# A change to a kernel

A Trainium2 kernel in Tile for eight cores. Each change is traced through the code before it is run; then its result is given, and at the end why.

## The inputs

From the reference program:

~~~python
D_MODEL = 1024
BATCH = 1
SEQ = 256
DEPTH = 2
HEAD_DIM = 64
D_MIX = D_MODEL
GROUP_W = D_MIX // 4
N_HEADS_A = GROUP_W // HEAD_DIM
N_HEADS_B = GROUP_W // HEAD_DIM
N_GROUPS_C = 4
N_GROUPS_D = 4
MOBA_BLOCK = 256
MOBA_TOPK = 3
QBLOCK = 128
ROPE_THETA = 500000.0
ROPE_DIM = HEAD_DIM // 4
SGU_CHUNK = 128
POOL_WINDOWS = (2, 4, 8, 16)
D_FF = 2816
CONV_WIDTH = 3
DN_ALPHA = (2 * DEPTH) ** 0.25
DN_BETA = (8 * DEPTH) ** -0.25
LN_EPS = 1e-5
IN_SIZES = (GROUP_W, GROUP_W, GROUP_W, GROUP_W, GROUP_W, GROUP_W, N_HEADS_B, GROUP_W, GROUP_W, GROUP_W)
IN_SPLITS = tuple(int(s) for s in np.cumsum(IN_SIZES)[:-1])
N_IN = int(sum(IN_SIZES))
kernel_name = "hybrid_moba_fox_sgu_pool_block"
_drawn_inputs = setup_float32
def setup_float32(seed: int = 0) -> dict:
    key = jax.random.key(0)
    ks = jax.random.split(key, 20)
    L = DEPTH
    nrm = jax.random.normal
    f32 = jnp.float32
    ch = GROUP_W // N_GROUPS_D
    return {
        'x': nrm(ks[0], (BATCH, SEQ, D_MODEL), f32),
        'w_in': nrm(ks[1], (L, D_MODEL, N_IN), f32) * D_MODEL ** -0.5,
        'b_forget': 3.0 + 0.1 * nrm(ks[2], (L, N_HEADS_B), f32),
        'sgu_ln_g': 1.0 + 0.05 * nrm(ks[3], (L, GROUP_W), f32),
        'sgu_ln_b': 0.02 * nrm(ks[4], (L, GROUP_W), f32),
        'sgu_w': nrm(ks[5], (L, N_GROUPS_C, SGU_CHUNK, SGU_CHUNK), f32) * SGU_CHUNK ** -0.5,
        'sgu_b': 1.0 + 0.1 * nrm(ks[6], (L, N_GROUPS_C, SGU_CHUNK), f32),
        'pool_w': nrm(ks[7], (L, N_GROUPS_D, ch, ch), f32) * ch ** -0.5,
        'pool_scale': 1.0 + 0.1 * nrm(ks[8], (L, GROUP_W), f32),
        'w_o': nrm(ks[9], (L, D_MIX, D_MODEL), f32) * D_MIX ** -0.5 * DN_BETA,
        'ln1_g': 1.0 + 0.05 * nrm(ks[10], (L, D_MODEL), f32),
        'ln1_b': 0.02 * nrm(ks[11], (L, D_MODEL), f32),
        'w_up': nrm(ks[12], (L, D_MODEL, 2 * D_FF), f32) * D_MODEL ** -0.5,
        'conv_w': nrm(ks[13], (L, CONV_WIDTH, 2 * D_FF), f32) * CONV_WIDTH ** -0.5,
        'conv_b': 0.02 * nrm(ks[14], (L, 2 * D_FF), f32),
        'w_down': nrm(ks[15], (L, D_FF, D_MODEL), f32) * D_FF ** -0.5 * DN_BETA,
        'ln2_g': 1.0 + 0.05 * nrm(ks[16], (L, D_MODEL), f32),
        'ln2_b': 0.02 * nrm(ks[17], (L, D_MODEL), f32),
    }
def setup_float32(seed=0):
    import zlib
    import numpy as np
    out = dict(_drawn_inputs(seed))
    spreads = {}
    factors = {'b_forget': 64.0,
     'sgu_ln_g': 8.0,
     'sgu_ln_b': 33.377,
     'sgu_b': 3.328,
     'pool_scale': 2.709,
     'conv_b': 6.606}
    for name, (base, spread) in spreads.items():
        noise = np.random.default_rng([zlib.crc32(name.encode()), seed]).standard_normal(out[name].shape)
        drawn = base * np.exp(spread * noise) if base else spread * noise
        out[name] = __import__('jax').numpy.asarray(drawn.astype(out[name].dtype))
    for name, factor in factors.items():
        out[name] = (out[name] * factor).astype(out[name].dtype)
    return out
def setup_inputs():
    return {k: jnp.asarray(v).astype(jnp.bfloat16) for k, v in setup_float32(0).items()}
~~~

## The kernel

This version passes the check below. Parts that the changes do not touch are left out, as marked.

~~~python
import numpy as np
import ml_dtypes
import concourse.bass as bass
from concourse import mybir
BF = mybir.dt.bfloat16
F32 = mybir.dt.float32
ACT = mybir.ActivationFunctionType
ALU = mybir.AluOpType
AX = mybir.AxisListType
CORES = ("core_a", "core_b", "hbm")
GROUPS = [list(range(8))]
ALPHA = float(4 ** 0.25)
# ... lines 13 to 18 stand in the diff
def input_shard_spec():
    return {
        "w_o": (None, None, CORES),
        "w_down": (None, None, CORES),
    }
def _constants():
# ... lines 25 to 30 left out
    pools, rows = [], []
# ... lines 32 to 35 left out
    for c in range(8):
# ... lines 37 to 39 left out
        pools.append(np.concatenate([band[:128], band[128:, 128:]], axis=1))
# ... lines 41 to 48 left out
        cs = np.concatenate([cc, ss], axis=1)
        cs = np.stack([cs * 0.125, cs], axis=1)
        cs = cs.reshape(2, 128, 64).transpose(1, 0, 2).reshape(128, 128)
        ex = np.tile(np.array([[flag, -0.5, 0.125, 1.0]], np.float32), (128, 1))
        rows.append(np.concatenate([cs, ex], axis=1))
    return shared, np.stack(pools).astype(bf), np.stack(rows).astype(np.float32)
def kernel(tc, ins, outs):
    nc = tc.nc
    out = outs[0]
    V, S, T, P = nc.vector, nc.scalar, nc.tensor, nc.gpsimd
    shared_np, pool_np, core_np = _constants()
    shared_d = nc.inline_tensor(shared_np, name="c_shared")
    pool_d = nc.inline_tensor(pool_np, name="c_pool")
    core_d = nc.inline_tensor(core_np, name="c_core")
    with (
# ... lines 64 to 67 left out
        tc.psum_pool(name="pbig", bufs=4) as pb,
        tc.psum_pool(name="ptr", bufs=2) as pt,
        tc.psum_pool(name="psm", bufs=1) as psm,
        tc.psum_pool(name="pdm", bufs=1) as pdm,
    ):
# ... lines 73 to 78 left out
        bufs = yT + z1 + z2 + aT[0] + aT[1] + sr
        with tc.manual_schedule(), tc.collective(replica_groups=GROUPS, shared_outs=[b[:] for b in bufs], sems=32) as cc:
            ld = nc.sync.dma_start
            la = nc.scalar.dma_start
            def after(dma, target, why="order"):
                tc.add_manual_dep(
                    dma.ins,
                    target.ins.name,
                    mybir.DependencyInfo(mybir.DependencyClass.Sync, mybir.DependencyReason.DATA),
                    reason=why,
                )
            apid = nc.scalar.partition_id()
# ... lines 91 to 93 left out
            ld(out=x_nat[:, 0], in_=ins["x"][0, 0:128])
            ld(out=idt[:], in_=shared_d[:, 0:128])
            ld(out=x_nat[:, 1], in_=ins["x"][0, 128:256])
            ident = idt[:]
            pid = nc.sync.partition_id()
# ... lines 99 to 105 stand in the diff
                    T.matmul(dm[:], lhsT=warm_t[:, 0:128], rhs=warm_t[:], start=True, stop=True)
            c32 = pid * 32
            grp = pid // 2
            qoff = pid * 64 + (pid // 4) * 512
            hb = pid % 4
            W = [wp.tile([128, 8, NW], BF, name=f"w_in{l}") for l in range(2)]
# ... lines 112 to 133 stand in the diff
                wo = ins["w_o"][l]
                return [
                    ld(out=w[0:64], in_=wo[0:512].rearrange("(r p) n -> p r n", p=64)),
                    ld(out=w[64:96], in_=wo[512:768].rearrange("(r p) n -> p r n", p=32)),
                    ld(out=w[96:128], in_=wo[768:1024].rearrange("(r p) n -> p r n", p=32)),
                ]
            def load_up(l):
                w = Wu[l]
                wu = ins["w_up"][l].rearrange("(r p) n -> p r n", p=128)
                return [
                    ld(out=w[:, q : q + 4, g * CH : (g + 1) * CH], in_=wu[:, q : q + 4, bass.ds(pid * CH + g * 2816, CH)])
                    for g in range(2)
                    for q in (0, 4)
                ]
            def load_down(l):
                w = Wd[l]
                wd = ins["w_down"][l].rearrange("(r c) n -> c r n", c=CH)
                return [ld(out=w[0:n, :, j], in_=wd[128 * j : 128 * j + n]) for j, n in enumerate(JW)]
# ... lines 152 to 159 stand in the diff
            flag = core[:, 128:129]
            mhalf = core[:, 129:130]
            qsc = core[:, 130:132]
            cr = cp.tile([8, 2, CH], BF, name="cr")
            vr = cp.tile([64, 128], BF, name="vr")
# ... lines 165 to 169 left out
            sh = cp.tile([128, 512], BF, name="sh")
            mask = sh[:, 0:128]
            U2 = sh[:, 128:384]
            upper = sh[:, 384:512]
# ... lines 174 to 179 left out
            agrp = apid // 2
            la(out=bsr[:], in_=ins["sgu_b"][:, bass.ds(agrp, 1)].rearrange("l g t -> g l t"))
            la(
                out=pw[:],
                in_=ins["pool_w"].rearrange("l g c d -> c l g d")[:, :, bass.ds(agrp, 1), bass.ds((apid % 2) * 32, 32)].rearrange("c l g d -> c l (g d)"),
            )
            la(out=psh[:], in_=ins["pool_scale"][:, bass.ds(apid * 32, 32)].rearrange("l c -> c l"))
            for k, o, n in (("conv_w", 0, 6), ("conv_b", 6, 2)):
                src = ins[k].rearrange("l t c -> (l t) c") if n == 6 else ins[k]
# ... lines 189 to 200 stand in the diff
                sem_i[0] += 1
                inc = cc.remote_dma_broadcast_einops(dst, src, remote_sem=s, repeat=pat)
                cc.wait_inc(s, inc, acquire=[dst])
            ones = cp.tile([128, 32], BF, name="ones")
            P.memset(ones[:], 1.0)
# ... lines 206 to 208 left out
            warm(11)
            xT = cp.tile([128, 8, 256], BF, name="xT")
            for i in range(2):
                p = pt.tile([128, 8, 128], BF, tag="tr", name="xtp")
# ... lines 213 to 215 left out
                warm(1)
            V.tensor_copy(out=bfb[:], in_=bfh[:])
            warm(4)
            xa = [cp.tile([128, 256], BF, name=f"xa{n}") for n in range(4)]
            VT = cp.tile([128, 64], BF, name="VT")
            own = cp.tile([128, 4, 2], F32, name="own")
            owna = cp.tile([128, 4, 2], F32, name="owna")
            CV = cp.tile([128, 3, 16], F32, name="CV")
# ... lines 224 to 230 stand in the diff
                V.tensor_tensor(out=wT[:], in0=sgt["p"][:], in1=upper.unsqueeze(1).to_broadcast([128, 2, 128]), op=ALU.mult)
            def prep_vt():
                sgt["v"] = pt.tile([128, 64], BF, tag="tr", name="vtp")
                T.transpose(sgt["v"][:], vr[:], ident[0:64, 0:64])
            def prep_conv():
                p = sgt["c"] = pb.tile([128, 512], F32, tag="big", name="cvp")[:, 0:24].bitcast(BF).rearrange("p (j n) -> p j n", j=3)
# ... lines 237 to 239 left out
            def prep():
                V.tensor_scalar(out=xa[0][:].unsqueeze(1), in0=xT[:, bass.ds(vpid, 1)], scalar1=ALPHA, scalar2=None, op0=ALU.mult)
                V.tensor_copy(out=own[:].unsqueeze(3), in_=VT[:].rearrange("p (n l r) -> p n l r", n=4, l=2)[:, :, :, bass.ds(vpid, 1)])
                mark = V.tensor_scalar(out=owna[:], in0=own[:], scalar1=ALPHA, scalar2=None, op0=ALU.mult)
                V.tensor_copy(out=CV[:, 0:2], in_=sgt["c"][:, 0:2])
                V.tensor_copy(out=CV[0:96, 2], in_=sgt["c"][0:96, 2])
# ... lines 246 to 251 left out
            def make_diag(l, js, e):
                res = []
                for j, g in sorted(PE_CONV):
                    for t in range(3):
# ... lines 256 to 259 left out
                        if e is S:
                            res.append(S.activation(out=d[0:n, 0:n], in_=ident[0:n, 0:n], func=ACT.Copy, scale=conv_p(j, g, l, t)))
                        else:
                            res.append(V.tensor_scalar(out=d[0:n, 0:n], in0=ident[0:n, 0:n], scalar1=conv_p(j, g, l, t), scalar2=None, op0=ALU.mult))
                        dg[l, j, g, t] = d
                return res
            fill = []
            def filler(n):
                for _ in range(n):
                    if fill:
                        fill.pop(0)()
                    else:
                        warm(1)
            def flush():
                while fill:
                    fill.pop(0)()
            def srow_part(o, w, a, n, base, l, late=False):
                gb = VT[:, base : base + 32].rearrange("p (t l r) -> p t l r", t=2, l=2)
                hold = {}
                def evac():
                    S.copy(out=o[:, a : a + n], in_=hold["p"][:])
                def step(r):
                    def go():
                        if r == 0:
                            hold["p"] = pb.tile([2, n], F32, tag="big", name="srp")
                        T.matmul(hold["p"][:], lhsT=gb[:, :, l, r], rhs=w[:, r, a : a + n], start=(r == 0), stop=(r == 7))
                        if r == 7 and not late:
                            evac()
                    return go
                fill.extend(step(r) for r in range(8))
                return evac
# ... lines 291 to 326 left out
                    stp = psm.tile([128, 2, 3], F32, tag="sm", name="stp")
# ... lines 328 to 336 left out
            def stats(n):
# ... lines 338 to 345 left out
                rs = kp.tile([128, 2], F32, name="rs")
                S.activation(out=rs[:], in_=lv[:], func=ACT.Exp, scale=-0.5)
                sb = kp.tile([128, 2, 6], BF, name="sb")
                S.activation(out=sb[:, :, 1], in_=lv[:], func=ACT.Exp, scale=0.5)
                V.tensor_copy(out=sb[:, :, 0], in_=red[:, :, 0])
                V.tensor_copy(out=sb[:, :, 2], in_=rs[:])
                V.tensor_tensor(out=sb[:, :, 4], in0=red[:, :, 0], in1=rs[:], op=ALU.mult)
                V.tensor_tensor(out=sb[:, :, 3], in0=rs[:], in1=sb[:, :, 2], op=ALU.subtract)
                return rs, sb
            def rows(sb, on_act):
                p = pt.tile([2, 256], F32, tag="tr", name="rowp")
                for i in range(2):
                    T.matmul(p[:, i * 128 : (i + 1) * 128], lhsT=sb[:, i, 0:2], rhs=ident, start=True, stop=True)
                o = kp.tile([2, 256], BF, name="rows")
                (S.copy if on_act else V.tensor_copy)(out=o[:], in_=p[:])
                return o
            def bcast_r(sb, on_act):
                p = psm.tile([128, 256], F32, tag="sm", name="bcp")
                for i in range(2):
                    h = slice(i * 128, (i + 1) * 128)
                    for q in range(2):
                        T.matmul(p[:, h], lhsT=sb[:, i, 2 + q : 3 + q].to_broadcast([128, 128]), rhs=ident, start=(q == 0), stop=(q == 1))
                rb = kp.tile([128, 256], F32, name="rb")
                (S.copy if on_act else V.tensor_copy)(out=rb[:], in_=p[:])
                return rb
            def bcast_m(sb):
                p = pt.tile([128, 256], F32, tag="tr", name="bcm")
                for i in range(2):
                    T.matmul(p[:, i * 128 : (i + 1) * 128], lhsT=sb[:, i, 4:5].to_broadcast([128, 128]), rhs=ident, start=True, stop=True)
                nb = kp.tile([128, 256], F32, name="nb")
                S.copy(out=nb[:], in_=p[:])
                return nb
            def residual(n, l, rb, nb, e=P):
                t = kp.tile([128, 256], F32, name="xt1")
                e.tensor_tensor(out=t[:], in0=zc[n][:], in1=rb[:], op=ALU.mult)
                t2 = kp.tile([128, 256], F32, name="xt2")
                e.tensor_tensor(out=t2[:], in0=t[:], in1=nb[:], op=ALU.add)
                gi = 0 if n % 2 == 0 else 2
                e.tensor_scalar(out=xa[n + 1][:], in0=t2[:], scalar1=owna[:, gi, l : l + 1], scalar2=owna[:, gi + 1, l : l + 1], op0=ALU.mult, op1=ALU.add)
            late = {}
            sIn = cp.tile([2, NW], BF, name="sIn")
            sU = [cp.tile([2, 2 * CH], BF, name=f"sU{l}") for l in range(2)]
# ... lines 388 to 395 stand in the diff
                f = kp.tile([128, 2], F32, name="f")
                vdb = kp.tile([128, 2, 128], BF, name="vdb")
                qkb = kp.tile([128, 2, 2, 64], BF, name="qkb")
                qkT = kp.tile([64, 2, 256], BF, name="qkT")
                bs = kp.tile([128, 2, 6], F32, name="bs")
# ... lines 401 to 411 left out
                def zmm(t, i, o, a, b, rr=range(8)):
                    for r in rr:
                        mm = T.matmul(t[i][:, o : o + b - a], lhsT=xin[:, r, half[i]], rhs=w[:, r, a:b], start=(r == 0), stop=(r == 7 and l == 0))
                    return mm
                def zcorr(t, i, o, a, b):
# ... lines 417 to 424 stand in the diff
                    V.scalar_tensor_tensor(out=lf[:], in0=f[:], scalar=0.0, in1=lg[:], op0=ALU.min, op1=ALU.subtract)
                    V.tensor_scalar(out=lh[:, 0], in0=lf[:], scalar1=flag, scalar2=None, op0=ALU.mult)
                    if p is not None:
                        qk_evac(0, p)
                    V.scalar_tensor_tensor(out=lh[:, 1], in0=lf[:], scalar=flag, in1=lh[:, 0], op0=ALU.mult, op1=ALU.subtract)
# ... lines 430 to 437 stand in the diff
                    for i in range(2):
                        V.bn_aggr(out=mv[:, i], in_=bs[:, i])
                    V.tensor_scalar(out=ve[:], in0=mv[:, :, 1], scalar1=EPS, scalar2=None, op0=ALU.add)
                    P.tensor_tensor(out=rv[:], in0=ve[:], in1=mhalf.to_broadcast([128, 2]), op=ALU.pow)
                def gate_norm2():
                    own_c = bass.ds((gpid % 2) * 32, 32)
                    for i in range(2):
                        P.tensor_scalar(out=vh[:, i], in0=gt[:, i, own_c], scalar1=mv[:, i, 0:1], scalar2=rv[:, i : i + 1], op0=ALU.subtract, op1=ALU.mult)
# ... lines 446 to 452 stand in the diff
                    V.tensor_tensor(out=t2[:, :, 0:8], in0=qk[:, :, 8:16], in1=cst[:, i, :, 16:24], op=ALU.mult)
                    V.tensor_tensor(out=t2[:, :, 8:16], in0=qk[:, :, 0:8], in1=cst[:, i, :, 24:32], op=ALU.mult)
                    V.tensor_tensor(out=qkb[:, i, :, 16:64], in0=qk[:, :, 16:64], in1=qk_s[i].unsqueeze(2).to_broadcast([128, 2, 48]), op=ALU.mult)
                    V.tensor_tensor(out=qkb[:, i, :, 0:16], in0=t1[:], in1=t2[:], op=ALU.add)
                def qk_trans(i):
                    qkp = pt.tile([64, 2, 128], BF, tag="tr", name="qkp")
                    for h in range(2):
                        T.transpose(qkp[:, h], qkb[:, i, h], ident)
                    return qkp
                def qk_evac(i, qkp, eng=V.tensor_copy):
                    eng(out=qkT[:, :, half[i]], in_=qkp[:])
                def vd(i):
                    src = za[i][:, NC : NC + 128]
                    if l:
                        V.tensor_scalar(out=vdb[:, i], in0=src, scalar1=r1[i], scalar2=None, op0=ALU.mult)
                    else:
                        S.copy(out=vdb[:, i], in_=src)
                cst, qk_s, r1 = cs, [qsc, qsc], [1.0, 1.0]
                uT = kp.tile([32, 256], BF, name="uT")
# ... lines 472 to 474 left out
                sm = kp.tile([128, 2], F32, name="sm")
                yd = kp.tile([32, 256], BF, name="yd")
                yc = kp.tile([32, 256], BF, name="yc")
                rc = kp.tile([128, 2], F32, name="rc")
                prT = kp.tile([128, 384], BF, name="prT")
                ya = kp.tile([64, 256], BF, name="ya")
                rng = ((0, 128), (128, 384))
                ps = {}
                def u_trans():
                    ps["u"] = psm.tile([32, 2, 128], BF, tag="sm", name="up_")
                    for i in range(2):
                        T.transpose(ps["u"][:, i], gt[:, i, 64:96], ident)
                def u_evac():
                    S.copy(out=uT[:], in_=ps["u"][:].rearrange("p a b -> p (a b)"))
                def score_tiles():
                    ps[1] = pb.tile([128, 512], F32, tag="big", name="S1")[:, 0:256]
                    ps[0] = pb.tile([128, 512], F32, tag="big", name="S0")[:, 0:128]
                def bias1():
                    S1 = ps[1]
                    T.matmul(S1, lhsT=lh[:, 0, 0:1].to_broadcast([128, 128]), rhs=U2, start=True, stop=False)
                    T.matmul(S1, lhsT=lh[:, 1, 0:1].to_broadcast([128, 128]), rhs=U2, start=False, stop=False)
                    T.matmul(S1[:, 128:256], lhsT=ident, rhs=mask, start=False, stop=False)
                    for n in range(2):
                        T.matmul(S1[:, 128:256], lhsT=lh[:, n, 1:2].to_broadcast([128, 128]), rhs=U2[:, 0:128], start=False, stop=False)
                def bias0():
                    S0 = ps[0]
                    T.matmul(S0, lhsT=ident, rhs=mask, start=True, stop=False)
                    for n in range(2):
                        T.matmul(S0, lhsT=lh[:, n, 0:1].to_broadcast([128, 128]), rhs=U2[:, 0:128], start=False, stop=False)
                def qk(i):
                    n = 128 * (i + 1)
                    T.matmul(ps[i], lhsT=qkT[:, 0, half[i]], rhs=qkT[:, 1, 0:n], start=False, stop=True)
                def rmax(i):
                    V.tensor_reduce(out=nm[:, i : i + 1], in_=ps[i], axis=AX.X, op=ALU.max, negate=True)
                def expo(i):
                    a, b = rng[i]
                    S.activation(out=pr[:, a:b], in_=ps[i], func=ACT.Exp, bias=nm[:, i : i + 1], scale=1.0, accum_out=sm[:, i : i + 1])
                def norm(i):
                    a, b = rng[i]
                    V.reciprocal(out=rc[:, i : i + 1], in_=sm[:, i : i + 1])
                    V.tensor_scalar(out=pr[:, a:b], in0=pr[:, a:b], scalar1=rc[:, i : i + 1], scalar2=None, op0=ALU.mult)
                def ptrans_t(i):
                    a, b = rng[i]
                    pp = ps["p", i] = pt.tile([128, 256], BF, tag="tr", name="pp")
                    for q in range(i + 1):
                        T.transpose(pp[:, 128 * q : 128 * q + 128], pr[:, a + 128 * q : a + 128 * q + 128], ident)
                def ptrans_v(i):
                    a, b = rng[i]
                    V.tensor_copy(out=prT[:, a:b], in_=ps["p", i][:, 0 : b - a])
                def attend(i):
                    a, b = rng[i]
# ... lines 526 to 540 stand in the diff
                def gate_mm():
                    mp = ps["m"] = psm.tile([32, 2, 128], F32, tag="sm", name="mp")
                    T.matmul(mp[:], lhsT=ones[0:1, 0:32], rhs=bsr[:, l].unsqueeze(1).to_broadcast([1, 2, 128]), start=True, stop=False)
# ... lines 544 to 554 stand in the diff
                    zmm(zb, 1, 0, NA, NW)
                    flush()
                if l == 0:
                    gelu()
                    warm(3)
                    u_trans()
                    warm(5)
                    gate_bn(0)
                    gate_bn(1)
                    gate_ag()
                    gate_norm2()
                    forget_a()
                    u_evac()
                    for i in range(2):
                        zmm(zb, i, 0, NA, NW)
                    rope(0)
                    forget_b()
                    prep_vt()
                    qkp = [qk_trans(0)]
                    qk_evac(0, qkp[0], S.copy)
                    S.copy(out=VT[:], in_=sgt["v"][:])
                    rope(1)
                    zmm(za, 0, NC, NC, NA)
                    vd(0)
                    qkp.append(qk_trans(1))
                    qk_evac(1, qkp[1])
                    score_tiles()
                    prep_sgu()
                    prep_sgu_v()
                    bias1()
                    bias0()
                    qk(1)
                    qk(0)
                    gate_mm()
                    zmm(za, 1, NC, NC, NA)
                    srow_part(sU[0], Wu[0], 0, CH, 0, 0)
                    srow_part(sU[0], Wu[0], CH, CH, 0, 0)
                else:
                    after(load_up(1)[0], mms[0])
                    load_o(1)
                    rs, sb = stats(1)
                    late["sIn"]()
                    mrow = rows(sb, False)
                    rb1 = bcast_r(sb, True)
                    nb1 = bcast_m(sb)
                    residual(1, 0, rb1, nb1)
                    zmm(za, 0, 0, 0, NA, range(2))
                    for i in range(2):
                        zcorr(zb, i, 0, NA, NW)
                    zmm(za, 0, 0, 0, NA, range(2, 8))
                    rqk = kp.tile([128, 2, 2], F32, name="rqk")
                    V.tensor_tensor(out=rqk[:], in0=rs[:].unsqueeze(2).to_broadcast([128, 2, 2]), in1=qsc.unsqueeze(1).to_broadcast([128, 2, 2]), op=ALU.mult)
                    csr = kp.tile([128, 2, 2, 32], F32, name="csr")
                    V.tensor_tensor(out=csr[:], in0=cs, in1=rs[:].unsqueeze(2).unsqueeze(3).to_broadcast([128, 2, 2, 32]), op=ALU.mult)
# ... lines 609 to 679 stand in the diff
                if l == 0:
                    prep()
                    after(load_in(1, (1, 2), nc.sync, pid)[0], make_diag(0, (0, 1), V)[2])
                    filler(8)
                    make_diag(0, (2,), S)
                zps = [pb.tile([128, 512], F32, tag="big", name="zo")[:, 0:128] for i in range(2)]
                def mm(i):
                    for r in range(8):
                        T.matmul(zps[i], lhsT=Wo[l][:, r], rhs=yT[l][:, r, half[i]], start=(r == 0), stop=False)
                    T.matmul(zps[i], lhsT=ident, rhs=xa[2 * l][:, half[i]], start=False, stop=True)
                post(zps, 2 * l, l, z1[l], mm, (1, 0), (5, 0))
                filler(1)
            def ffn(l):
                zin = z1[l]
                wu = Wu[l]
                hp = [pb.tile([128, 2, 256], F32, tag="big", name=f"hp{j}") for j in range(2)]
                hp2 = [pb.tile([128, 512], F32, tag="big", name=f"hp2{i}")[:, 0:256].rearrange("p (g t) -> p g t", g=2) for i in range(2)]
                ac = [kp.tile([128, 256], BF, name=f"ac{j}") for j in range(3)]
                hs = [[kp.tile([128, 256], BF, name=f"hs{g}") for g in range(2)] for j in range(3)]
                def up(j, g, r, h):
                    o = slice(g * CH + 128 * j, g * CH + 128 * j + JW[j])
# ... lines 701 to 704 left out
                def corr(j, i=None):
                    for g in range(2):
                        o = slice(g * CH + 128 * j, g * CH + 128 * j + JW[j])
                        if j == 2:
                            T.matmul(hp2[i][0 : JW[j], g], lhsT=sU[l][:, o], rhs=mrow[:, half[i]], start=False, stop=(g == 1))
                        else:
                            T.matmul(hp[j][0 : JW[j], g], lhsT=sU[l][:, o], rhs=mrow[:], start=False, stop=(g == 1))
                def scale(j, a, b):
                    n = JW[j]
                    for g in (1, 0):
                        src = hp2[a // 128][0:n, g] if j == 2 else hp[j][0:n, g, a:b]
                        V.tensor_tensor(out=hs[j][g][0:n, a:b], in0=src, in1=rb[0:n, a:b], op=ALU.mult)
                def conv(j, g, a, b):
                    n = JW[j]
                    t = hs[j][g]
                    if (j, g) in PE_CONV:
                        ps = (pt.tile([128, 256], F32, tag="tr", name="cvps") if a == 0 else pb.tile([128, 256], F32, tag="big", name="cvps"))
# ... lines 722 to 732 left out
                def act(j, cg, cv, a, b):
# ... lines 734 to 736 left out
                    if (j, 1) in PE_CONV:
                        res = V.scalar_tensor_tensor(out=ac[j][0:n, a:b], in0=cv[0:n, a:b], scalar=conv_bias(j, 1, l), in1=sg[0:n, a:b], op0=ALU.add, op1=ALU.mult)
                    else:
                        res = (P if j == 0 else V).tensor_tensor(out=ac[j][0:n, a:b], in0=cv[0:n, a:b], in1=sg[0:n, a:b], op=ALU.mult)
# ... lines 741 to 757 left out
                rs, sb = stats(2 * l)
                S.preload_act_table_set("silu_and_others")
                mrow = rows(sb, False)
# ... lines 761 to 798 left out
                        zd.extend(pb.tile([128, 512], F32, tag="big", name="zd")[:, 0:128] for _ in range(2))
# ... lines 800 to 836 left out
            cols = [slice(512 * c, 512 * c + 512) for c in range(2)]
            res = kp.tile([128, 2, 2, 512], BF, name="res")
# ... lines 839 to 842 left out
            rs = kp.tile([128, 2], F32, name="frs")
# ... lines 844 to 846 left out
                    U[i, c] = pb.tile([128, 512], F32, tag="big", name="fu")
# ... lines 848 to 879 left out
~~~

## The check

Each version is built for the chip and then run in the instruction-level simulator with its race detector on. The run must end, and the outputs must be finite and agree with the reference within bounds. A version can fail by a data race, a semaphore race, a deadlock, NaN or inf, wrong values, a read of memory that it has not written, or a refusal by the build. The simulator fills memory that was never written with NaN and refuses most reads of bytes that still belong to an earlier tile. Tile gives a tile its slot at its first write; tiles of one tag take their slots in the order in which the code first writes them, while other ready work may be reordered; a deadlock over slots is found when the kernel is built.

## Change 1, to the kernel above

~~~diff
--- before.py
+++ after.py
@@ -13,6 +13,8 @@
 EPS = 1e-5
 NEG = -1e30
 NW = 353
+NA = 224
+NC = 96
 CH = 352
 JW = (128, 128, 96)
 PE_CONV = {(0, 0), (1, 0), (2, 0), (2, 1)}
@@ -99,7 +101,7 @@
             warm_t = cp.tile([128, 256], BF, name="warm_t")
             V.memset(warm_t[:], 0.0)
             vpid = nc.vector.partition_id()
-            S.preload_act_table_set("gelu_and_others")
+            S.preload_act_table_set("natural_log_exp_and_others")
             dm = pdm.tile([128, 256], F32, tag="dm", name="dm")
             def warm(n):
                 for _ in range(n):
@@ -112,22 +114,21 @@
             Wo = [wp.tile([128, 8, 128], BF, name=f"w_o{l}") for l in range(2)]
             Wu = [wp.tile([128, 8, 2 * CH], BF, name=f"w_up{l}") for l in range(2)]
             Wd = [wp.tile([128, 8, 3, 128], BF, name=f"w_dn{l}") for l in range(2)]
-            def in_cols(p, l):
+            def in_cols(p):
                 q = p * 64 + (p // 4) * 512
-                o = 1 - l
                 return (
                     (0, 64, (p // 2) * 64 + 1796),
                     (64, 32, p * 32 + 1540),
-                    (224 * l + 96 * o, 1, p % 4 + 1536),
+                    (224, 1, p % 4 + 1536),
                     (225, 64, q),
                     (289, 64, q + 256),
-                    (96 + o, 64, q + 512),
-                    (160 + o, 64, (p // 2) * 64 + 2052),
+                    (96, 64, q + 512),
+                    (160, 64, (p // 2) * 64 + 2052),
                 )
             def load_in(l, ks, eng, p):
                 w = W[l]
                 wi = ins["w_in"][l].rearrange("(r p) n -> p r n", p=128)
-                cols = in_cols(p, l)
+                cols = in_cols(p)
                 return [eng.dma_start(out=w[:, :, cols[k][0] : cols[k][0] + cols[k][1]], in_=wi[:, :, bass.ds(cols[k][2], cols[k][1])]) for k in ks]
             def load_o(l):
                 w = Wo[l]
@@ -152,8 +153,8 @@
             bfh = cp.tile([128, 2, 1], BF, name="bfh")
             bfb = cp.tile([128, 2, 1], F32, name="bfb")
             P.dma_start(out=bfh[:], in_=ins["b_forget"][:, bass.ds(gpid % 4, 1)].partition_broadcast(128))
-            load_in(0, (0, 1, 2), nc.scalar, apid)
-            load_in(0, (3, 4), nc.sync, pid)
+            load_in(0, (2, 3, 0, 1), nc.scalar, apid)
+            load_in(0, (4,), nc.sync, pid)
             core = cp.tile([128, 132], F32, name="core")
             ld(out=core[:], in_=core_d[bass.ds(pid, 1)].rearrange("a p n -> p (a n)"))
             cs = core[:, 0:128].rearrange("p (i h n) -> p i h n", i=2, h=2)
@@ -189,12 +190,12 @@
                 P.dma_start(out=cr[o : o + n], in_=src.rearrange("a (g c) -> a g c", g=2)[:, :, bass.ds(gpid * CH, CH)])
             for n, k in enumerate(("sgu_ln_g", "sgu_ln_b")):
                 P.dma_start(out=lngb[:, n], in_=ins[k][:, bass.ds(gpid * 32, 32)].partition_broadcast(128))
+            ld(out=sh[:], in_=shared_d[:, 128:640])
             load_in(0, (5, 6), nc.sync, pid)
-            ld(out=sh[:], in_=shared_d[:, 128:640])
             ld(out=sgw[:], in_=ins["sgu_w"].rearrange("l g t s -> t l g s")[:, :, bass.ds(grp, 1)].rearrange("t l g s -> t l (g s)"))
             ld(out=pm[:], in_=pool_d[bass.ds(pid, 1)].rearrange("a p n -> p (a n)"))
-            load_up(0)
             load_o(0)
+            up0 = load_up(0)
             sem_i = [0]
             def gather(dst, src, pat="R p f -> S p R f"):
                 s = cc.sems[sem_i[0]]
@@ -224,7 +225,7 @@
             wT = cp.tile([128, 2, 128], BF, name="wT")
             sgt = {}
             def prep_sgu():
-                sgt["p"] = psm.tile([128, 2, 128], BF, tag="sm", name="wtp")
+                sgt["p"] = pt.tile([128, 2, 128], BF, tag="tr", name="wtp")
                 for l in range(2):
                     T.transpose(sgt["p"][:, l], sgw[:, l], ident)
             def prep_sgu_v():
@@ -388,8 +389,6 @@
             half = [slice(0, 128), slice(128, 256)]
             def mixer(l, xin):
                 w = W[l]
-                NC = 97 - l
-                NA = 225 - l
                 zb = [pb.tile([128, 512], F32, tag="big", name=f"zb{i}") for i in range(2)]
                 za = [pb.tile([128, 512], F32, tag="big", name=f"za{i}") for i in range(2)]
                 gt = kp.tile([128, 2, 96], BF, name="gt")
@@ -417,8 +416,6 @@
                     T.matmul(t[i][:, o : o + b - a], lhsT=mrow[:, half[i]], rhs=sIn[:, a:b], start=False, stop=True)
                 def forget_a():
                     V.scalar_tensor_tensor(out=af[:], in0=f[:], scalar=-1.0, in1=f[:], op0=ALU.mult, op1=ALU.max)
-                    if l == 0:
-                        S.preload_act_table_set("natural_log_exp_and_others")
                     S.activation(out=ef[:], in_=af[:], func=ACT.Exp, scale=-1.0)
                     S.activation(out=lg[:], in_=ef[:], func=ACT.Ln, bias=1.0)
                 def forget_b(p=None):
@@ -430,8 +427,6 @@
                 def gelu():
                     for i in range(2):
                         S.activation(out=gt[:, i], in_=za[i][:, 0:96], func=ACT.Gelu, scale=r1[i])
-                    for i in range(2 * (1 - l)):
-                        S.activation(out=f[:, i : i + 1], in_=za[i][:, 96:97], func=ACT.Identity, scale=r1[i], bias=bfb[:, l])
                 def gate_bn(i):
                     V.bn_stats(out=bs[:, i], in_=gt[:, i, 0:64])
                 def gate_ag():
@@ -446,7 +441,7 @@
                     P.tensor_tensor(out=vg[:], in0=vh[:], in1=lngb[:, 0, l].unsqueeze(1).to_broadcast([128, 2, 32]), op=ALU.mult)
                     P.tensor_tensor(out=vn[:], in0=vg[:], in1=lngb[:, 1, l].unsqueeze(1).to_broadcast([128, 2, 32]), op=ALU.add)
                 def rope(i):
-                    qk = zb[i][:, l : l + 128].rearrange("p (h d) -> p h d", h=2)
+                    qk = zb[i][:, 1:129].rearrange("p (h d) -> p h d", h=2)
                     t1 = kp.tile([128, 2, 16], F32, name="t1")
                     t2 = kp.tile([128, 2, 16], F32, name="t2")
                     V.tensor_tensor(out=t1[:], in0=qk[:, :, 0:16], in1=cst[:, i, :, 0:16], op=ALU.mult)
@@ -526,15 +521,16 @@
                     op = pt.tile([64, 128], F32, tag="tr", name="op")
                     for q in range(i + 1):
                         T.matmul(op[:], lhsT=vdb[:, q, 0:64], rhs=prT[:, a + 128 * q : a + 128 * q + 128], start=(q == 0), stop=(q == i))
-                    V.tensor_copy(out=ya[:, half[i]], in_=op[:])
+                    res = V.tensor_copy(out=ya[:, half[i]], in_=op[:])
                     gather(yT[l][0:64, :, half[i]], ya[:, half[i]])
+                    return res
                 def pool_mm():
                     ps["d"] = pb.tile([128, 512], F32, tag="big", name="dp_")[0:64, 0:256]
                     T.matmul(ps["d"], lhsT=vdb[:, 0, 64:128], rhs=pm[:, 0:256], start=True, stop=False)
                     T.matmul(ps["d"][:, 128:256], lhsT=vdb[:, 1, 64:128], rhs=pm[:, 256:384], start=False, stop=True)
                     S.copy(out=pdT[:], in_=ps["d"])
                 def pool_out():
-                    dq = pb.tile([128, 512], F32, tag="big", name="dq")[0:32, 0:256] if l else pt.tile([32, 256], F32, tag="tr", name="dq")[:]
+                    dq = pb.tile([128, 512], F32, tag="big", name="dq")[0:32, 0:256]
                     T.matmul(dq, lhsT=pw[:, l], rhs=pdT[:], start=True, stop=True)
                     S.activation(out=yd[:], in_=dq, func=ACT.Copy, scale=psc[:, l : l + 1])
                     gather(yT[l][96:128], yd[:])
@@ -544,11 +540,50 @@
                     for q in range(2):
                         T.matmul(mp[:, q], lhsT=vn[:, q], rhs=wT[:, l], start=False, stop=(q == 1))
                 def gate_out():
-                    V.tensor_tensor(out=yc[:], in0=ps["m"][:].rearrange("p a b -> p (a b)"), in1=uT[:], op=ALU.mult)
+                    res = V.tensor_tensor(out=yc[:], in0=ps["m"][:].rearrange("p a b -> p (a b)"), in1=uT[:], op=ALU.mult)
                     gather(yT[l][64:96], yc[:])
+                    return res
                 qkp = []
+                def forget():
+                    for i in range(2):
+                        if l:
+                            V.tensor_scalar(out=f[:, i : i + 1], in0=zb[i][:, 0:1], scalar1=r1[i], scalar2=bfb[:, l], op0=ALU.mult, op1=ALU.add)
+                        else:
+                            V.tensor_scalar(out=f[:, i : i + 1], in0=zb[i][:, 0:1], scalar1=bfb[:, l], scalar2=None, op0=ALU.add)
+                    forget_a()
+                    S.preload_act_table_set("gelu_and_others")
+                    rope(0)
+                    rope(1)
+                    qkp.append(qk_trans(0))
+                def scores():
+                    gelu()
+                    S.preload_act_table_set("natural_log_exp_and_others")
+                    qkp.append(qk_trans(1))
+                    forget_b(qkp[0])
+                    qk_evac(1, qkp[1])
+                    score_tiles()
+                    bias1()
+                    bias0()
+                    qk(1)
+                    qk(0)
+                    gate_bn(0)
+                    gate_bn(1)
+                    gate_ag()
+                    gate_norm2()
+                    u_trans()
                 if l == 0:
-                    mms = [zmm(za, i, 0, 0, NC) for i in range(2)]
+                    zmm(zb, 0, 0, NA, NW)
+                    zmm(zb, 1, 0, NA, NW)
+                    forget()
+                    for i in range(2):
+                        zmm(za, i, 0, 0, NC)
+                    scores()
+                    for i in range(2):
+                        zmm(za, i, NC, NC, NA)
+                    prep_vt()
+                    prep_sgu()
+                    srow_part(sU[0], Wu[0], 0, CH, 0, 0)
+                    srow_part(sU[0], Wu[0], CH, CH, 0, 0)
                 else:
                     mms = [zmm(zb, 0, 0, NA, NW)]
                     filler(1)
@@ -609,71 +644,41 @@
                     cst, qk_s = csr[:], [rqk[:, 0], rqk[:, 1]]
                     r1 = [rs[:, i : i + 1] for i in range(2)]
                     zmm(za, 1, 0, 0, NA, range(6))
-                    for i in range(2):
-                        V.tensor_scalar(out=f[:, i : i + 1], in0=zb[i][:, 0:1], scalar1=r1[i], scalar2=bfb[:, l], op0=ALU.mult, op1=ALU.add)
-                    forget_a()
-                    S.preload_act_table_set("gelu_and_others")
-                    rope(0)
-                    rope(1)
-                    qkp.append(qk_trans(0))
+                    forget()
                     zmm(za, 1, 0, 0, NA, range(6, 8))
                     for i in range(2):
                         zcorr(za, i, 0, 0, NA)
-                    gelu()
-                    S.preload_act_table_set("natural_log_exp_and_others")
-                    qkp.append(qk_trans(1))
-                    forget_b(qkp[0])
-                    qk_evac(1, qkp[1])
-                    score_tiles()
-                    bias1()
-                    bias0()
-                    qk(1)
-                    qk(0)
-                    gate_bn(0)
-                    gate_bn(1)
-                    gate_ag()
-                    gate_norm2()
-                    u_trans()
+                    scores()
                     srow_part(sU[1], Wu[1], 0, CH, 0, 1)
                     srow_part(sU[1], Wu[1], CH, CH, 0, 1)
                 rmax(1)
                 rmax(0)
-                if l == 0:
-                    gate_out()
                 expo(1)
                 expo(0)
+                vd(0)
+                vd(1)
                 if l == 0:
-                    vd(1)
-                    norm(1)
-                    norm(0)
-                    filler(2)
+                    S.copy(out=VT[:], in_=sgt["v"][:])
+                    prep_sgu_v()
                     V.tensor_copy(out=psc[:], in_=psh[:])
-                else:
-                    vd(0)
-                    vd(1)
-                    warm(5)
-                    pool_mm()
-                    u_evac()
-                    norm(1)
-                    norm(0)
-                    warm(2)
+                warm(5)
+                pool_mm()
+                u_evac()
+                norm(1)
+                norm(0)
+                warm(2)
                 ptrans_t(1)
-                if l:
-                    pool_out()
+                pool_out()
                 ptrans_t(0)
-                if l:
-                    filler(1)
+                filler(1)
                 ptrans_v(1)
                 ptrans_v(0)
+                attend(1)
+                last = attend(0)
+                gate_mm()
+                gt_op = gate_out()
                 if l == 0:
-                    pool_mm()
-                attend(1)
-                attend(0)
-                if l:
-                    gate_mm()
-                    gate_out()
-                if l == 0:
-                    pool_out()
+                    after(up0[2], last)
                     prep_conv()
                 else:
                     filler(9)
~~~

### Trace

1. Hunks in order.
- `NA = 224`, `NC = 96` become module constants, replacing layer-dependent locals.
- The first ACT table preload becomes natural_log_exp.
- `in_cols` loses `l`. The forget column is always 224, gate 96, v 160.
- W_in[0] loads are redistributed over the scalar and sync queues.
- `sh` loads before `load_in(0,(5,6))`, and `load_o(0)` before `load_up(0)`, whose handles are kept as `up0`.
- `prep_sgu` goes from tag "sm" to "tr".
- `forget_a` and `gelu` lose their layer-0 branches. `rope` reads `zb[:, 1:129]`.
- `attend` and `gate_out` return instructions. `dq` is always "big".
- `forget()` and `scores()` are shared by both layers, and layer 0 is reordered.
- The tail is merged. `after(up0[2], last)` is new.

2. Column map. The widths are 0–64, 64–96, 96–160, 160–224, 224, 225–289 and 289–353, so all 353 columns have a writer. Queue scalar loads k=2,3,0,1; sync loads 4, then 5 and 6. `zmm(zb, i, 0, NA, NW)` puts 129 columns at 0: forget at 0, q and k at 1–128. `rope` takes 1:129 and `vd` takes 96:224, the two 64-wide gate/value loads. With l=1 the old formulas already gave 224, 96 and 96/160, so layer 1 is unchanged. Is forget read from anywhere else? `gelu` now reads only 0:96 and its old read of column 96 is gone. The map is consistent.

3. Forget on layer 0: `V.tensor_scalar(out=f[:, i : i + 1], in0=zb[i][:, 0:1], scalar1=bfb[:, l], ...)`. One PSUM tensor input with a [128,1] fp32 pointer scalar is legal on VectorE. `bfb` is written by `V.tensor_copy(out=bfb[:], in_=bfh[:])`, traced before the mixer. `r1` is `[1.0, 1.0]` and `cst, qk_s` are set before the branch, so the closures find them; layer 1 rebinds all three before `forget()`.

4. ACT tables. Exp and Ln in `forget_a` run with natural_log_exp active, then gelu_and_others is loaded, `gelu` runs, then natural_log_exp returns before `expo`. The Trainium skill puts exp and ln together in that set and copy in every set. Each shown function has its table.

5. The za bank. `zmm(za, i, 0, 0, NC)` ends its group, `gelu` reads 0:96, then `zmm(za, i, NC, NC, NA)` starts a second group in the same bank. Could its start flag destroy 0:96? The Trainium skill's PSUM page says the flag clears bits, not data, and nothing accumulates into 0:96 any more. The engine overlap of gelu's read with the write is in one tile, so the dependency tracker orders it.

6. Tag "tr", 2 slots, layer 0: qkp0 (A), qkp1 (B), vtp (A), wtp (B), then pp1, pp0, op1, op0.
- vtp needs `qk_evac(0, p)` inside `forget_b`, and wtp needs `qk_evac(1)`; both are V instructions in `scores()`, before it ends.
- vtp's slot needs `S.copy(out=VT[:], ...)`, issued after `vd(1)`.
- wtp's slot needs `prep_sgu_v()`, on V before `norm`; pp1 and pp0 take these two slots.
- op1 and op0 need the two `ptrans_v`, placed before `attend`.

No release sits behind its own waiter.

7. Tag "sm", 1 slot: `up_` is written by `u_trans`, released by `u_evac`, and then `mp` in `gate_mm`. `wtp` no longer competes. `vn` comes from Pool, `wT` from V and `uT` from `u_evac`, all issued before `gate_mm` and `gate_out`.

8. Tag "big", 4 slots: zb0, zb1, za0, za1, then S1 (zb0 free after rope), S0, dp_, dq, srp from `filler(1)` and cvp, for which `expo(1)`, `expo(0)`, `vd(0)` and `vd(1)` free four slots. `filler(8)` runs r=1..7 of srp with its evacuation, and r=0 of the second srp (the slot of dp_). zo1 takes dq's slot and zo0 a freed one (cvp after prep's CV copies, or srp). No cycle arises.

9. Srow inputs. The first step reads `VT` and `Wu[0][:, 0, 0:352]`. `VT` is copied on S earlier in trace order. That weight block is `up0[0]`, which is not held back.

10. Filler count. Formerly 2 + 8 of the 16 steps ran before `post`, leaving 6; now 1 + 8 leaves 7. Layer 1 leaves 16 − 1 − 9 = 6. Could the last step, which evacuates the second half of `sU[0]`, stay undone before `corr` reads it, while its bank is held? After `post(..., (1, 0), (5, 0))` comes `filler(1)`. If the pairs are filler counts, 1 + 5 + 1 = 7 exactly. The bodies of `post` and part of `ffn` are left out, so this margin cannot be settled from the printed lines.

11. `after(up0[2], last)`. `up0` order is g outer, q inner, so `up0[2]` is g=1, q=0: columns 352–704, rows r 0–3. It waits on the V copy in `attend(0)`. Does anything before that copy read these bytes? Only step r=0 of the first half runs before, on g=0. Does `last` need a sync DMA queued behind `up0[2]`? `sh`, `sgw`, `pm`, W_in parts and `load_o(0)` are all issued ahead. The gather of `attend(1)` reads `ya[:, half[1]]`, while `last` writes half 0. A held DMA traced before its target also occurs in `after(load_in(1, ...)[0], make_diag(...)[2])`, whose arguments are evaluated left to right; but there the span is short. Here the longer span contains left-out lines 206–208 and 213–215, and the queue used by the gathers is not shown. The visible chain of `last` (zmm, rope, scores, expo, norm, ptrans, attend) has no link back to the queue behind it.

12. Names. `mms` is now defined only in the layer-1 branch, which is its only shown user. `gt_op` is unused. `sgt["v"]` and `sgt["p"]` are filled by `prep_vt` and `prep_sgu` before `S.copy` and `prep_sgu_v`. `prep()` needs `VT` and `sgt["c"]`, both earlier.

13. Weighing. No printed line shows a fault. The riskiest new accesses are the g=1 reads of `Wu[0]` behind the held DMA, closed by `last` having no dependence on that queue, and the srow step count, which fits at 7 if the pairs mean filler counts. The forecast is a pass, with a hang or an unwritten `sU[0]` half as the residual risk.

Verdict before the run: it passes the check (chance of passing: 76 in 100).

### Result

The version deadlocked.

~~~text
concourse.bass_interp.DeadlockException: Deadlock detected!
Tile S1_363 (needed by I-365, InstMatmult from kernel.py::489) is waiting for a slot of tag 'big' of pool 'pbig' (bufs=4); all of that tag's slots are held by za0_268, za1_269, zb0_266, zb1_267.
If the tiles on a line above must be live at the same time, raise bufs= for their tag or give some of them another tag.
Core 0, ins I-208, InstDMACopy from kernel.py::145 deadlocked waiting for instruction I-564, InstTensorCopy from kernel.py::524 to complete in instruction I-208
Core 0, ins I-209, InstDMACopy from kernel.py::145 deadlocked waiting for instruction I-208, InstDMACopy from kernel.py::145 to start in instruction I-209
Core 0, ins I-366, InstMatmult from kernel.py::490 deadlocked waiting for instruction I-365, InstMatmult from kernel.py::489 to start in instruction I-366
Core 0, ins I-367, InstMatmult from kernel.py::491 deadlocked waiting for instruction I-366, InstMatmult from kernel.py::490 to start in instruction I-367
Core 0, ins I-368, InstMatmult from kernel.py::493 deadlocked waiting for instruction I-367, InstMatmult from kernel.py::491 to start in instruction I-368
Core 0, ins I-368, InstMatmult from kernel.py::493 deadlocked waiting for instruction I-366, InstMatmult from kernel.py::490 to start in instruction I-368
Core 0, ins I-369, InstMatmult from kernel.py::493 deadlocked waiting for instruction I-368, InstMatmult from kernel.py::493 to start in instruction I-369
Core 0, ins I-369, InstMatmult from kernel.py::493 deadlocked waiting for instruction I-366, InstMatmult from kernel.py::490 to start in instruction I-369
Core 0, ins I-370, InstMatmult from kernel.py::496 deadlocked waiting for instruction I-369, InstMatmult from kernel.py::493 to start in instruction I-370
Core 0, ins I-370, InstMatmult from kernel.py::496 deadlocked waiting for instruction I-365, InstMatmult from kernels/tile
~~~

## Trying a fix

The message says that `S1_363`, first written by I-365 in `bias1`, finds all four 'big' slots held by za0, za1, zb0 and zb1. The change adds a layer-0 branch that calls `scores()`, but the old `if l == 0:` block after `flush()` stays and runs too. Its `zmm(zb, i, 0, NA, NW)` writes zb0 and zb1 again, so neither is released after the first `rope`; za0 and za1 also have later uses. Those uses stand behind I-365 on TensorE. I-208, `up0[2]`, waits for I-564, and I-209 waits behind it: consequences. The message is cut at I-370. The repair must give layer 0 one pass. Removing the old block does so; more slots would keep duplicate work. The old `else:` body then joins layer 1's first branch.

~~~diff
--- before.py
+++ after.py
@@ -590,40 +590,4 @@
                     zmm(zb, 1, 0, NA, NW)
                     flush()
-                if l == 0:
-                    gelu()
-                    warm(3)
-                    u_trans()
-                    warm(5)
-                    gate_bn(0)
-                    gate_bn(1)
-                    gate_ag()
-                    gate_norm2()
-                    forget_a()
-                    u_evac()
-                    for i in range(2):
-                        zmm(zb, i, 0, NA, NW)
-                    rope(0)
-                    forget_b()
-                    prep_vt()
-                    qkp = [qk_trans(0)]
-                    qk_evac(0, qkp[0], S.copy)
-                    S.copy(out=VT[:], in_=sgt["v"][:])
-                    rope(1)
-                    zmm(za, 0, NC, NC, NA)
-                    vd(0)
-                    qkp.append(qk_trans(1))
-                    qk_evac(1, qkp[1])
-                    score_tiles()
-                    prep_sgu()
-                    prep_sgu_v()
-                    bias1()
-                    bias0()
-                    qk(1)
-                    qk(0)
-                    gate_mm()
-                    zmm(za, 1, NC, NC, NA)
-                    srow_part(sU[0], Wu[0], 0, CH, 0, 0)
-                    srow_part(sU[0], Wu[0], CH, CH, 0, 0)
-                else:
                     after(load_up(1)[0], mms[0])
                     load_o(1)
~~~

With one layer-0 pass, zb0 and zb1 have their last reads in `rope(0)` and `rope(1)`, before `S1` and `S0` need slots. `dp_` and `dq` find free slots after `expo` and `vd`. Layer 0 queues 16 filler steps; 9 run before `post`, leaving 7, which fit 1 + 5 + 1 if its pairs are filler counts. That count and the long hold on `up0[2]` are the remaining risks; no printed dependency of `last` leads back to it, so a pass is likely. Chance of passing: 82 in 100.

The patched version passed the check.

The pass confirms that deleting the old block cures the fault; the patched version was not run on a chip. It adds no order and gives up nothing of the change: the shared helpers and `after(up0[2], last)` stay. The forecast's 1 + 5 + 1 fillers rest on the left-out body of `post`; the pass does not prove that reading. The code shows no second place to mend.

## Why change 1 failed

Tile frees a slot only after its tile's last access in the whole traced program, wherever that access stands. Before the change, layer 0 called `score_tiles()` once, after both `rope` calls and `vd(0)`, so zb0, zb1 and za0 were finished when S1 and S0 needed slots. The rule is Tile's: the message names the slot and its holders.

On a chip. The build stops while the instructions are being ordered, so no program exists and nothing reaches a chip.

The trace in hindsight. Step 8 went wrong: "S1 (zb0 free after rope)". It took the rope in `forget()` as zb0's last access without searching for later uses. The printed kernel still shows `gelu()` through `srow_part(sU[0], Wu[0], CH, CH, 0, 0)` after `flush()`. The hunk starting at -544 ends before these lines and the next starts at -609.

The same omission spoils other steps:
- Step 4: the second `gelu()` follows the preload of natural_log_exp.
- Step 6: the "tr" list lacks a second vtp, wtp and pair of qkp.
- Step 7: `up_` and `mp` each come twice.
- Step 10: four `srow_part` calls in layer 0 queue 32 steps, so 23 remain after nine, not 7. Its count of 16 for layer 0 is right for the kernel before the change and for the patched version, where the residual risk it named did not stop the run.
- Step 11: the chain of `last` leaves out the old block. Its finding that `last` has no link back to the queue behind the held DMA stands: the patched version keeps that `after` and passes.
- Step 13: "No printed line shows a fault" falls with step 8.

Apart from the omission, steps 1 and 2 mislabel two loads, without effect on the result: column 96 takes the attention values, which `attend` reads as `vdb[:, q, 0:64]`, and column 160 the pool input, which `pool_mm` reads as `vdb[:, 0, 64:128]`. The gate's columns are 0 to 95, which `gelu` reads.

To carry over. When a change moves a branch's work into new helpers, check hunk by hunk that the old branch is really deleted. Then find a tile's last access in the whole resulting code before calling its slot free.
